# Rescheduling of the attention, shared-expert and first-gather stages across engines, and a split final row sum with Pool helping

A Trainium2 kernel in raw Bass, reviewed for correctness before it was run.

## The reference

~~~python
import jax, jax.numpy as jnp
from jax import lax
import numpy as np
D_MODEL = 1024
BATCH = 1
SEQ = 512
DEPTH = 1
CHUNK = 64
D_MIX = D_MODEL
D_GMLP = D_MIX // 2
GMLP_GROUPS = 4
GMLP_GROUP_DIM = D_GMLP // GMLP_GROUPS
GMLP_BLOCK = 128
D_SB = D_MIX - D_GMLP
SB_HEADS = 8
SB_HEAD_DIM = D_SB // SB_HEADS
SB_QBLOCK = 128
N_EXPERTS = 64
TOP_K = 8
N_GROUPS = 8
TOPK_GROUPS = 4
D_EXPERT = D_MODEL // 4
D_SHARED = D_EXPERT
ROUTED_SCALE = 2.5
EPS = 1e-6
D_IN = 2 * D_GMLP + 3 * D_SB
kernel_name = 'hybrid_gmlp_stickbreak_moe_block'
def rmsnorm(x, g):
    xf = x.astype(jnp.float32)
    y = xf * lax.rsqrt(jnp.mean(xf * xf, axis=-1, keepdims=True) + EPS)
    return (y * g.astype(jnp.float32)).astype(x.dtype)
def layernorm(x, g, b):
    xf = x.astype(jnp.float32)
    mu = jnp.mean(xf, axis=-1, keepdims=True)
    var = jnp.mean(jnp.square(xf - mu), axis=-1, keepdims=True)
    y = (xf - mu) * lax.rsqrt(var + EPS)
    return (y * g.astype(jnp.float32) + b.astype(jnp.float32)).astype(x.dtype)
def gmlp_spatial_gating(u, v, ln_g, ln_b, w_s, b_s):
    B, S, _ = v.shape
    v = layernorm(v, ln_g, ln_b)
    i = jnp.arange(GMLP_BLOCK)
    mask = (i[None, :] // CHUNK) <= (i[:, None] // CHUNK)
    w = jnp.where(mask, w_s, 0.0)
    vb = v.reshape(B, S // GMLP_BLOCK, GMLP_BLOCK, GMLP_GROUPS, GMLP_GROUP_DIM)
    mixed = jnp.einsum('gij,bnjgc->bnigc', w, vb) + b_s.T[None, None, :, :, None]
    return u * mixed.reshape(B, S, D_GMLP)
def stick_breaking_attention(q, k, v):
    S = q.shape[2]
    scale = SB_HEAD_DIM ** -0.5
    outs = []
    for blk in range(S // SB_QBLOCK):
        q0 = blk * SB_QBLOCK
        kv_len = q0 + SB_QBLOCK
        qb = q[:, :, q0:kv_len].astype(jnp.float32)
        kb = k[:, :, :kv_len].astype(jnp.float32)
        vb = v[:, :, :kv_len]
        z = jnp.einsum('bhqd,bhkd->bhqk', qb, kb) * scale
        t = q0 + jnp.arange(SB_QBLOCK)[:, None]
        s = jnp.arange(kv_len)[None, :]
        mask = s < t
        log_1mb = jnp.where(mask, jax.nn.log_sigmoid(-z), 0.0)
        between = lax.cumsum(log_1mb, axis=3, reverse=True) - log_1mb
        a = jnp.where(mask, jnp.exp(jax.nn.log_sigmoid(z) + between), 0.0)
        outs.append(jnp.einsum('bhqk,bhkd->bhqd', a.astype(vb.dtype), vb))
    return jnp.concatenate(outs, axis=2)
def route(h, w_router, router_bias):
    T = h.shape[0]
    scores = jax.nn.sigmoid(h.astype(jnp.float32) @ w_router.astype(jnp.float32))
    biased = scores + router_bias.astype(jnp.float32)
    grouped = biased.reshape(T, N_GROUPS, N_EXPERTS // N_GROUPS)
    group_score = lax.top_k(grouped, 2)[0].sum(-1)
    _, top_groups = lax.top_k(group_score, TOPK_GROUPS)
    group_mask = (top_groups[:, :, None] == jnp.arange(N_GROUPS)[None, None, :]).any(axis=1)
    expert_mask = jnp.repeat(group_mask, N_EXPERTS // N_GROUPS, axis=1)
    masked = jnp.where(expert_mask, biased, -jnp.inf)
    _, idx = lax.top_k(masked, TOP_K)
    w = jnp.take_along_axis(scores, idx, axis=1)
    w = w / jnp.sum(w, axis=-1, keepdims=True) * ROUTED_SCALE
    return jnp.einsum('tk,tke->te', w, jax.nn.one_hot(idx, N_EXPERTS, dtype=jnp.float32))
def moe_ffn(h, w_router, router_bias, w_gate, w_up, w_down, ws_gate, ws_up, ws_down):
    B, S, D = h.shape
    gates = route(h.reshape(B * S, D), w_router, router_bias).reshape(B, S, N_EXPERTS).astype(h.dtype)
    def per_seq(args):
        hs, gs = args
        g = jnp.einsum('sd,edf->sef', hs, w_gate)
        u = jnp.einsum('sd,edf->sef', hs, w_up)
        act = jax.nn.silu(g) * u * gs[:, :, None]
        return jnp.einsum('sef,efd->sd', act, w_down)
    routed = lax.map(per_seq, (h, gates))
    shared = (jax.nn.silu(h @ ws_gate) * (h @ ws_up)) @ ws_down
    return routed + shared
def setup_inputs(seed: int = 0) -> dict:
    key = jax.random.key(seed)
    ks = jax.random.split(key, 24)
    n = lambda k, shape, s: jax.random.normal(k, shape, jnp.float32) * s
    L, D, E, F = DEPTH, D_MODEL, N_EXPERTS, D_EXPERT
    return {
        'x': n(ks[0], (BATCH, SEQ, D), 1.0),
        'c': n(ks[1], (BATCH, D), 1.0),
        'w_ada': n(ks[2], (L, D, 6 * D), 0.5 * D ** -0.5),
        'b_ada': n(ks[3], (L, 6 * D), 0.02),
        'g_pre_mix': 1.0 + n(ks[4], (L, D), 0.02),
        'w_in': n(ks[5], (L, D, D_IN), D ** -0.5),
        'ln_sgu_g': 1.0 + n(ks[6], (L, D_GMLP), 0.02),
        'ln_sgu_b': n(ks[7], (L, D_GMLP), 0.02),
        'w_spatial': n(ks[8], (L, GMLP_GROUPS, GMLP_BLOCK, GMLP_BLOCK), GMLP_BLOCK ** -0.5),
        'b_spatial': 1.0 + n(ks[9], (L, GMLP_GROUPS, GMLP_BLOCK), 0.1),
        'g_branch': 1.0 + n(ks[10], (L, D_MIX), 0.02),
        'w_out': n(ks[11], (L, D_MIX, D), D_MIX ** -0.5),
        'g_post_mix': 1.0 + n(ks[12], (L, D), 0.02),
        'g_pre_ffn': 1.0 + n(ks[13], (L, D), 0.02),
        'w_router': n(ks[14], (L, D, E), D ** -0.5),
        'router_bias': n(ks[15], (L, E), 0.01),
        'w_gate': n(ks[16], (L, E, D, F), D ** -0.5),
        'w_up': n(ks[17], (L, E, D, F), D ** -0.5),
        'w_down': n(ks[18], (L, E, F, D), F ** -0.5),
        'ws_gate': n(ks[19], (L, D, D_SHARED), D ** -0.5),
        'ws_up': n(ks[20], (L, D, D_SHARED), D ** -0.5),
        'ws_down': n(ks[21], (L, D_SHARED, D), D_SHARED ** -0.5),
        'g_post_ffn': 1.0 + n(ks[22], (L, D), 0.02),
    }
def reference(x, c, w_ada, b_ada, g_pre_mix, w_in, ln_sgu_g, ln_sgu_b, w_spatial, b_spatial,
              g_branch, w_out, g_post_mix, g_pre_ffn, w_router, router_bias, w_gate, w_up,
              w_down, ws_gate, ws_up, ws_down, g_post_ffn):
    B, S, D = x.shape
    sc = jax.nn.silu(c)
    for l in range(DEPTH):
        mod = (sc @ w_ada[l] + b_ada[l])[:, None, :]
        sh1, sc1, ga1, sh2, sc2, ga2 = jnp.split(mod, 6, axis=-1)
        h = rmsnorm(x, g_pre_mix[l]) * (1.0 + sc1) + sh1
        proj = h @ w_in[l]
        uv = jax.nn.gelu(proj[..., :2 * D_GMLP])
        u, v = uv[..., :D_GMLP], uv[..., D_GMLP:]
        q, k, vv = jnp.split(proj[..., 2 * D_GMLP:], 3, axis=-1)
        to_heads = lambda t: t.reshape(B, S, SB_HEADS, SB_HEAD_DIM).transpose(0, 2, 1, 3)
        o_sb = stick_breaking_attention(to_heads(q), to_heads(k), to_heads(vv))
        o_sb = o_sb.transpose(0, 2, 1, 3).reshape(B, S, D_SB)
        o_g = gmlp_spatial_gating(u, v, ln_sgu_g[l], ln_sgu_b[l], w_spatial[l], b_spatial[l])
        mixed = jnp.concatenate([rmsnorm(o_g, g_branch[l, :D_GMLP]),
                                 rmsnorm(o_sb, g_branch[l, D_GMLP:])], axis=-1)
        x = x + ga1 * rmsnorm(mixed @ w_out[l], g_post_mix[l])
        h = rmsnorm(x, g_pre_ffn[l]) * (1.0 + sc2) + sh2
        y = moe_ffn(h, w_router[l], router_bias[l], w_gate[l], w_up[l], w_down[l],
                    ws_gate[l], ws_up[l], ws_down[l])
        x = x + ga2 * rmsnorm(y, g_post_ffn[l])
    return x
_drawn_inputs = setup_inputs
def setup_inputs(seed=0):
    import zlib
    import numpy as np
    out = dict(_drawn_inputs(seed))
    spreads = {}
    factors = {'g_pre_mix': 3.143,
     'ln_sgu_g': 6.824,
     'ln_sgu_b': 7.047,
     'g_branch': 4.027,
     'g_post_mix': 3.784,
     'g_post_ffn': 8.0}
    for name, (base, spread) in spreads.items():
        noise = np.random.default_rng([zlib.crc32(name.encode()), seed]).standard_normal(out[name].shape)
        drawn = base * np.exp(spread * noise) if base else spread * noise
        out[name] = __import__('jax').numpy.asarray(drawn.astype(out[name].dtype))
    for name, factor in factors.items():
        out[name] = (out[name] * factor).astype(out[name].dtype)
    return out
~~~

## The kernel before

This version passed the check below.

Parts that the change does not touch are left out, as marked.

~~~python
from contextlib import ExitStack
import concourse.bass as bass
from concourse import mybir
F32 = mybir.dt.float32
F32R = mybir.dt.float32r
BF16 = mybir.dt.bfloat16
I32 = mybir.dt.int32
U32 = mybir.dt.uint32
ALU = mybir.AluOpType
ACT = mybir.ActivationFunctionType
AX_X = mybir.AxisListType.X
P = 128
D = 1024
T = 512
TT = T // P
KD = D // P
KH = KD // 2
WO_RING = 3
DG = 512
GROUPS = 4
HEADS = 8
HD = 64
CHUNK = 64
E = 64
TOPK = 8
EG = 8
EPG = E // EG
TOPG = 4
F = 256
KF = F // P
SCALE_ROUTED = 2.5
EPS = 1e-6
NEG = -1.0e30
CAP = 40.0
BANK = 512
OVER = TOPK * T // P
COLS = E + OVER + 2
VC = 6
BIG_ROW = 1 << 17
POOL_K = 2
def block_kernel(nc, x, c, w_ada, b_ada, g_pre_mix, w_in, ln_sgu_g, ln_sgu_b, w_spatial, b_spatial,
                 g_branch, w_out, g_post_mix, g_pre_ffn, w_router, router_bias, w_gate, w_up,
                 w_down, ws_gate, ws_up, ws_down, g_post_ffn, out):
    with ExitStack() as ctx:
        def sem(name):
            return ctx.enter_context(nc.semaphore(name))
# ... lines 47 to 49 left out
        KB = 1024
        raw = at("raw", [P, 2, 3, 2048], F32, 0)
        whi = at("whi", [P, 2, 3, 2048], F32R, 48 * KB)
        wlo = at("wlo", [P, 2, 3, 2048], F32R, 96 * KB)
        yall = at("yall", [P, TT, 9, D], F32, 0)
        ada = [at("ada0", [P, 2, D], F32, 0), at("ada1", [P, 2, D], F32, 8 * KB),
               at("ada2", [P, 2, D], F32, 136 * KB)]
# ... lines 57 to 88 left out
        hg = at("hg", [P, KD, P], F32, 160 * KB)
        hthi = at("hthi", [P, KD, P], F32R, 164 * KB)
        htlo = at("htlo", [P, KD, P], F32R, 168 * KB)
        ysb = at("ysb", [P, D], F32, 172 * KB)
# ... lines 93 to 118 left out
        negmask = at("negmask", [P, P], BF16, small0 + 1024)
        wsp = at("wsp", [P, GROUPS, P], F32, small0 + 1280)
        sq = at("sq", [P, T], F32, small0 + 1280)
        wspt = at("wspt", [P, GROUPS, P], F32, small0 + 3328)
        ident = small("ident", [P, P], F32)
        identb = small("identb", [P, P], BF16)
# ... lines 125 to 142 left out
        gb = small("gb", [P, KD], F32)
        bsp = small("bsp", [P, GROUPS], F32)
        rb = small("rb", [P, E], F32)
        wr = at("wr", [P, KD, E], F32, 190 * KB)
# ... lines 147 to 179 left out
        ps = ctx.enter_context(nc.psum_tensor("ps", [P, 8 * BANK], F32))
        def bank(b, n=1):
            return ps[:, b * BANK:(b + n) * BANK]
        h_rows = nc.dram_tensor("h_rows", [T, D], F32, kind="Internal").ap()
        y_rows = nc.dram_tensor("y_rows", [9 * T, D], F32, kind="Internal").ap()
# ... lines 185 to 218 left out
        h1_dve = sem("h1_dve")
        wsp_tr = sem("wsp_tr")
        wsp_ok = sem("wsp_ok")
        proj_mm = sem("proj_mm")
        proj_ev = sem("proj_ev")
# ... lines 224 to 252 left out
        ssg_ok = sem("ssg_ok")
        sact_ok = sem("sact_ok")
        sat_tr = sem("sat_tr")
        sat_ev = sem("sat_ev")
# ... lines 257 to 273 left out
        onehot_ok = sem("onehot_ok")
        idx_mm = sem("idx_mm")
        idx_ok = sem("idx_ok")
        gather_go = sem("gather_go")
        scatter_go = sem("scatter_go")
        gathered = sem("gathered")
        ht_tr = sem("ht_tr")
        hthi_ok = sem("hthi_ok")
        htlo_ok = sem("htlo_ok")
        gu_mm = sem("gu_mm")
        silu_ok = sem("silu_ok")
        act_ok = sem("act_ok")
        at_tr = sem("at_tr")
        acthi_ok = sem("acthi_ok")
        actlo_ok = sem("actlo_ok")
        dn_mm = sem("dn_mm")
        y_ok = sem("y_ok")
        idxs_ok = sem("idxs_ok")
        scattered = sem("scattered")
        v_loop = sem("v_loop")
        y_in = [sem(f"y_in{t}") for t in range(TT)]
        ysum_ok = sem("ysum_ok")
        out_ok = sem("out_ok")
        out_done = sem("out_done")
        ada_v = w_ada.rearrange("(p k) n -> p k n", k=KD)
        win_v = w_in.rearrange("(p k) n -> p k n", k=KD)
        wo_v = w_out.rearrange("(k p) n -> p k n", p=P)
        wg_v = w_gate.rearrange("e (p k) f -> e p (k f)", k=KD)
        wu_v = w_up.rearrange("e (p k) f -> e p (k f)", k=KD)
        wd_v = w_down.rearrange("e (p k) n -> e p (k n)", k=KF)
        y_v = y_rows.rearrange("(r t p) n -> t p r n", r=9, p=P)
        SC1, SH1, GA1, SC2, SH2, GA2 = 1, 0, 2, 4, 3, 5
        def ada_slot(n):
            slots = [m % 3 if m < 9 else m % 2 for m in range(n + 1)]
            same = [m for m in range(n + 1) if slots[m] == slots[n]]
            return slots[n], len(same), same[-2] if len(same) > 1 else None
        CHUNKS = [SC1, SH1, GA1, SC2, SH2, GA2]
        COLG = [DG, 0, 2 * DG, 2 * DG + 512, 2 * DG + 1024]
        PIECES = 2 * len(COLG)
        H1_BANK = [0, 1, 2, 3, 4, 5, 6, 4]
        H2_BANK = [6, 2, 0, 4]
        SH_BANK = [3, 0, 1, 3]
        ZOFF = {3: 0, 2: 512, 0: 896, 1: 1024}
        ZW = {t: P * (t + 1) for t in range(TT)}
        AOFF = {j: ZOFF[TT - 1 - j] for j in range(TT)}
        AW = {j: T - P * j for j in range(TT)}
        ST_X, ST_VS, ST_V, ST_G, ST_S, ST_O = range(6)
        def part(tile, slot, piece, c0, c1):
            if isinstance(slot, int):
                return tile[:, slot, piece, c0:c1]
            return tile[:, bass.ds(slot, 1), piece, c0:c1].rearrange("p s f -> p (s f)")
        def pair_out(ac, A, ct):
            ac.wait_ge(o_mm, 2 * ct + 2)
            if ct >= 1:
                ac.wait_ge(ss_mm, ct)
            A(sq[:, :], bank(6), ACT.Square)
            A(mixhi[1][:, ct, :], bank(6), ACT.Copy, scale=gb[:, 4 + ct:5 + ct]).then_inc(o_ev, 1)
        block = ctx.enter_context(nc.Block())
        @block.sync
        def _(sp):
            sp.dma_start(c_col[:, :], c.rearrange("(p k) -> p k", k=KD)).then_inc(c_in, 16)
            for n in range(4 * len(CHUNKS)):
# ... lines 336 to 380 left out
                    freed(1 + t)
                    load_piece(2, 0, w_in_sem[0], t)
                sp.wait_ge(sdn_ev, t + 1)
                sp.dma_start(y_rows[8 * T + t * P:8 * T + (t + 1) * P, :], ysh[t % 2][:, :])\
                  .then_inc(ysh_out[t % 2], 16)
            load(3, 1, w_in_sem[1], lambda p_: freed(4 + p_))
            with sp.Fori(2, E // 2) as i:
                for s in range(2):
                    load(i * 2 + s, s, w_in_sem[s], lambda p_: freed(i * 6 + (3 * s - 5 + p_)))
            sp.wait_ge(over_ok, 1)
            n = sp.value_load(nover[0:1, 0:1], min_val=0, max_val=OVER)
            with sp.If(n > 0):
                with sp.Fori(0, n) as j:
                    e = sp.value_load(eid[0:1, bass.ds(j, 1)], min_val=0, max_val=E - 1)
                    load(e, 0, wx_in, lambda p_: freed(j * 3 + (3 * (E - 1) + 1 + p_)))
            sp.wait_ge(scattered, n * 16 + 16 * E)
            for t in range(TT):
                if t == 0:
                    sp.wait_ge(ysh_out[0], 16 * TT // 2)
                    sp.wait_ge(ysh_out[1], 16 * TT // 2)
                sp.dma_start(yall[:, t], y_v[t]).then_inc(y_in[t], 16)
            for t in range(TT):
                sp.wait_ge(out_ok, t + 1)
                sp.dma_start(out[t * P:(t + 1) * P, :], xs[:, t, :]).then_inc(out_done, 16)
            sp.wait_ge(out_done, 16 * TT)
        @block.gpsimd
        def _(gp):
            step = [0]
            def then(ins):
                step[0] += 1
                ins.then_inc(pool_step, 1)
                gp.wait_ge(pool_step, step[0])
            last_row, last_routed = gp.to_reg(T - 1), gp.to_reg(TOPK * T - 1)
            def pick(tile, op, fill, pattern, mult, base_=0):
                return gp.affine_select(out=tile, in_=tile, compare_op=op, fill=fill, base=base_,
                                        pattern=pattern, channel_multiplier=mult)
            gp.memset(ones[:, :], 1.0)
            gp.memset(onesb[:, :], 1.0)
            gp.memset(ident[:, :], 0.0)
            gp.memset(identb[:, :], 0.0)
            gp.memset(negmask[:, :], 0.0)
# ... lines 422 to 452 left out
            for j in range(2 * KD):
                gp.wait_ge(wohi_ok, j + 1)
                cols = slice((j % 2) * 512, (j % 2 + 1) * 512)
                gp.tensor_tensor(wolo[:, j // 2, cols], woraw[:, j % WO_RING], wohi[:, j // 2, cols].bitcast(F32),
                                 ALU.subtract).then_inc(wolo_ok, 1)
            gp.wait_ge(o_mm, HEADS)
            gp.wait_ge(a_ok, HEADS)
            gp.dma_start(wsgu[:, 0], ws_gate.rearrange("(p k) f -> p k f", k=KD)).then_inc(wsgu_in, 16)
            gp.dma_start(wsgu[:, 1], ws_up.rearrange("(p k) f -> p k f", k=KD)).then_inc(wsgu_in, 16)
# ... lines 462 to 513 left out
            gp.wait_ge(over_ok, 1)
            n = gp.value_load(nover[0:1, 0:1], min_val=0, max_val=OVER)
            with gp.If(n > 0):
                with gp.Fori(0, n) as j:
                    e = gp.value_load(eid[0:1, bass.ds(j, 1)], min_val=0, max_val=E - 1)
                    gp.tensor_tensor(posb[:, :, bass.ds(j + E, 1)].rearrange("p t b -> p (t b)"),
                                     posb[:, :, bass.ds(e, 1)].rearrange("p t b -> p (t b)"),
                                     offs[:, bass.ds(j, 1)].to_broadcast([P, TT]), ALU.add)
                    gp.tensor_copy(vtab[:, :, bass.ds(j + E, 1), :].rearrange("p t b v -> p t (b v)"),
                                   vtab[:, :, bass.ds(e, 1), :].rearrange("p t b v -> p t (b v)"))
            gp.sem_inc(fill_ok, 1)
            one(3, 1, 1, 2)
            with gp.Fori(2, E // 2) as i:
                for s in range(2):
                    one(i * 2 + s, s, s, 2)
            with gp.If(n > 0):
                with gp.Fori(E, n + E) as b:
                    one(b, b % 2, 0, 2)
            scatter(n + (E - 2))
            scatter(n + (E - 1))
        @block.scalar
        def _(ac):
            A = nc.scalar.activation
            step = [0]
            def then(ins):
                step[0] += 1
                ins.then_inc(a_step, 1)
                ac.wait_ge(a_step, step[0])
            def load(dst, src):
                ac.dma_start(dst, src).then_inc(vec_in, 16)
            def load_row(dst, src):
                ac.dma_start(dst, src).then_inc(row_in, 16)
            load(bsc[:, :], b_ada[SC1 * D:(SC1 + 1) * D].rearrange("(p k) -> p k", k=KD))
            load(bsh[:, :], b_ada[SH1 * D:(SH1 + 1) * D].rearrange("(p k) -> p k", k=KD))
            load(gpm[:, :], g_pre_mix.rearrange("(p k) -> p k", k=KD))
            load(wsp[:, :, :], w_spatial.rearrange("g i j -> i g j"))
            with nc.allow_non_contiguous_dma(reason="two short vectors by column"):
                load(gb[:, :], g_branch.rearrange("(k p) -> p k", p=P))
                load(bsp[:, :], b_spatial.rearrange("g i -> i g"))
            ac.wait_ge(c_in, 16)
            A(sc_col[:, :], c_col[:, :], ACT.Silu).then_inc(sc_ok, 1)
# ... lines 555 to 565 left out
            for t in range(TT):
                A(z1[:, t].rearrange("p k q -> p q k"), xs[:, t, :].rearrange("p (q k) -> p q k", k=KD),
                  ACT.Copy, scale=rs[:, ST_X, t:t + 1]).then_inc(z_ok, 1)
            def piece_high(i):
                ac.wait_ge(win_in[i % 2], 16 * (i // 2 + 1))
                if i >= 2:
                    ac.wait_ge(proj_mm, 4 * (i - 1))
                A(wphi[:, i % 2], wraw[:, i % 2], ACT.Copy).then_inc(wphi_ok, 1)
            ac.wait_ge(ab_ok, 1)
            for k in range(KD):
# ... lines 576 to 582 left out
            def evacuate(g):
                for m in range(4):
# ... lines 585 to 590 left out
                    elif g == 2:
                        ins = A(qt[:, m, :], src, ACT.Copy, scale=HD ** -0.5)
                    elif g == 3:
                        ins = A(kt[:, m, :], src, ACT.Copy)
                    else:
                        ins = A(vv[:, m, :], src, ACT.Copy)
                    ins.then_inc(proj_ev, 1)
            def gated_out(k):
                ac.wait_ge(og_tr, k + 1)
                A(mixhi[0][:, k, :], bank(4 + k % 2), ACT.Copy, scale=gb[:, k:k + 1]).then_inc(og_ev, 1)
            piece_high(1)
            piece_high(2)
# ... lines 603 to 635 left out
            evacuate(4)
            for h in range(HEADS + 1):
                if h < HEADS:
                    ac.wait_ge(z_mm, h + 1)
                    if h >= 2:
# ... lines 641 to 643 left out
                if h >= 1:
                    g = h - 1
                    ac.wait_ge(att_tr, g + 1)
                    if g >= 2:
                        ac.wait_ge(o_mm, g - 1)
                    A(at_sb[:, g % 2, :], ps[:, 3 * BANK:3 * BANK + 1280], ACT.Copy).then_inc(a_ok, 1)
                if h < HEADS:
                    for n in (2 * h, 2 * h + 1):
                        ac.wait_ge(wo_in[n % WO_RING], 16 * (n // WO_RING + 1))
                        A(wohi[:, n // 2, (n % 2) * 512:(n % 2 + 1) * 512], woraw[:, n % WO_RING], ACT.Copy)\
                            .then_inc(wohi_ok, 1)
                if h >= 3 and h % 2 == 1:
# ... lines 656 to 658 left out
            def shared_silu(t):
                ac.wait_ge(sgu_mm, t + 1)
                if t >= 1:
                    ac.wait_ge(sact_ok, t)
                A(sg[:, :], bank(SH_BANK[t])[:, 0:F], ACT.Silu).then_inc(ssg_ok, 1)
            def shared_evac(t):
                ac.wait_ge(sat_tr, t + 1)
                if t >= 2:
                    ac.wait_ge(sdn_mm, t - 1)
                A(sht[:, t % 2], bank(6)[:, 0:F].rearrange("p (k q) -> p k q", k=KF), ACT.Copy)\
                    .then_inc(sat_ev, 1)
            def shared_rows(t):
                ac.wait_ge(sdn_mm, t + 1)
                if t >= 2:
                    ac.wait_ge(ysh_out[t % 2], 16)
                A(ysh[t % 2][:, :], bank(4, 2), ACT.Copy).then_inc(sdn_ev, 1)
            def high(b, wslot, rslot, piece, landed):
                ac.wait_ge(*landed)
                A(part(whi, wslot, piece, 0, 2048), raw[:, rslot, piece, :], ACT.Copy).then_inc(hi_ok, 1)
            def branch_g(t):
                ac.wait_ge(wo_mm, t + 1)
# ... lines 680 to 684 left out
                b0 = (t % 2) * 4
                A(o_sb[:, t % 2, :], bank(b0, 2), ACT.Copy, scale=rs[:, ST_G, t:t + 1]).then_inc(wo_a, 1)
            def squares_s(t):
                ac.wait_ge(wo_o, t + 1)
# ... lines 689 to 692 left out
            def rows_out(t):
                ac.wait_ge(h2_tr, t + 1)
                A(h2t[:, :, t * P:(t + 1) * P], bank(H2_BANK[t], 2).rearrange("p (k q) -> p k q", k=KD), ACT.Copy)\
                    .then_inc(h2_ev, 1)
            for t in range(TT):
# ... lines 698 to 703 left out
                    take_root(ST_O, t - 1, t)
                squares_s(t)
                take_root(ST_S, t, t + 1)
                if t == TT - 1:
                    rows_out(1)
                    rows_out(2)
                squares_o(t)
            take_root(ST_O, TT - 1, TT)
            shared_silu(0)
            high(0, 0, 0, 0, (w_in_sem[0][0], 16))
            rows_out(TT - 1)
            ac.wait_ge(lg_mm, 1)
            A(scores[:, :, :], ps[:, 2 * BANK:2 * BANK + TT * E].rearrange("p (t e) -> p t e", t=TT),
              ACT.Sigmoid).then_inc(sig_ok, 1)
            high(0, 0, 0, 1, (w_in_sem[0][1], 16))
            shared_evac(0)
            shared_silu(1)
            shared_rows(0)
            shared_evac(1)
            high(0, 0, 0, 2, (w_in_sem[0][2], 16))
            shared_silu(2)
            shared_rows(1)
            shared_evac(2)
            shared_silu(3)
            shared_rows(2)
            shared_evac(3)
            ac.wait_ge(ht_tr, 1)
            A(hthi[:, :, :], bank(0, 2).rearrange("p (k q) -> p k q", k=KD), ACT.Copy).then_inc(hthi_ok, 1)
            shared_rows(3)
            def silu(b):
                ac.wait_ge(gu_mm, b + 1)
                A(sg[:, :], bank(2)[:, 0:F], ACT.Silu).then_inc(silu_ok, 1)
            def ht_high(b):
                ac.wait_ge(ht_tr, b + 1)
                A(hthi[:, :, :], bank(0, 2).rearrange("p (k q) -> p k q", k=KD), ACT.Copy).then_inc(hthi_ok, 1)
            def y_out(b):
                ac.wait_ge(scattered, b * 16)
                A(ysb[:, :], bank(4, 2), ACT.Copy).then_inc(y_ok, 1)
            def one(b, wslot, rslot, landed, first):
                high(b, wslot, rslot, 0, landed[0])
                high(b, wslot, rslot, 1, landed[1])
                if first == 1:
                    ac.wait_ge(gu_mm, b)
                    A(sg[:, :], bank(2)[:, 0:F], ACT.Silu).then_inc(silu_ok, 1)
                else:
                    silu(b - 1)
                ht_high(b)
                if first >= 2:
                    ac.wait_ge(dn_mm, b - 1)
                high(b, wslot, rslot, 2, landed[2])
                if first == 2:
                    A(ysb[:, :], bank(4, 2), ACT.Copy).then_inc(y_ok, 1)
                if first > 2:
                    y_out(b - 2)
# ... lines 758 to 775 left out
            for t in range(TT):
                ac.wait_ge(ysum_ok, t + 1)
                A(junk[:, :], yall[:, t, 0, :], ACT.Square, accum_out=stat[:, ST_S, t:t + 1]).then_inc(sumsq, 1)
                take_root(ST_S, t, t + 1)
        @block.tensor
        def _(pe):
# ... lines 782 to 829 left out
            def mix(g):
                if g >= 2:
                    pe.wait_ge(og_ok, g - 1)
                mm(bank(4 + g % 2), wspt[:, g, :], v_sb[:, :, g * P:(g + 1) * P], start=True, stop=True)\
                    .then_inc(mixed_mm, 1)
            def gated_tr(k):
# ... lines 836 to 843 left out
            pe.wait_ge(vec_in, 16 * 6)
            for g in range(GROUPS):
                ins = transpose(bank(4)[:, g * P:(g + 1) * P], wsp[:, g, :])
            ins.then_inc(wsp_tr, 1)
            project(2)
            project(3)
# ... lines 850 to 852 left out
            modulation_row(3)
            pe.wait_ge(wsp_ok, 1)
            pe.wait_ge(vn_ok, 1)
            mix(0)
# ... lines 857 to 861 left out
            modulation_row(4)
            pe.wait_ge(og_ok, GROUPS)
            gated_tr(0)
            gated_tr(1)
# ... lines 866 to 873 left out
            def scores_mm(h):
# ... lines 875 to 884 left out
                ins.then_inc(z_mm, 1)
            def weights_tr(h):
                pe.wait_ge(att_ok, h + 1)
                if h >= 1:
# ... lines 889 to 894 left out
                ins.then_inc(att_tr, 1)
            def values_mm(h):
                r0, ct = HD * (h % 2), h // 2
                pe.wait_ge(a_ok, h + 1)
                if h % 2 == 0 and h >= 2:
                    pe.wait_ge(o_lo, ct)
                for j in range(TT):
                    ins = mm(bank(6)[r0:r0 + HD, j * P:T], vv[:, j, h * HD:(h + 1) * HD],
                             at_sb[:, h % 2, AOFF[j]:AOFF[j] + AW[j]], start=(j == 0), stop=(j == TT - 1),
                             skip_group_check=True)
                ins.then_inc(o_mm, 1)
            def squares_mm(ct):
                pe.wait_ge(o_ev, ct + 1)
                for t in range(TT):
                    ins = mm(ps[:, 7 * BANK + 4 * t + ct:7 * BANK + 4 * t + ct + 1], sq[:, t * P:(t + 1) * P],
                             ones[:, 0:1], start=True, stop=True)
                ins.then_inc(ss_mm, 1)
            for h in range(HEADS + 2):
                if h < HEADS:
                    scores_mm(h)
                if h >= 2:
                    values_mm(h - 2)
                if 1 <= h <= HEADS:
                    weights_tr(h - 1)
                if h >= 4 and h % 2 == 0:
                    squares_mm((h - 4) // 2)
            squares_mm(3)
            def out_proj(t):
                b0 = (t % 2) * 4
                if t == 0:
                    pe.wait_ge(wolo_ok, 2 * KD)
                    pe.wait_ge(o_lo, 4)
                if t == 1:
                    pe.wait_ge(rs_sb_ok, 1)
                if t >= 2:
                    pe.wait_ge(wo_o, t - 1)
                for br in range(2):
                    if t == 3 and br == 1:
                        pe.wait_ge(h2_ev, 1)
                    for hf in range(2):
                        for k in range(4):
                            for n, (m_, w) in enumerate(((mixhi, wohi), (mixhi, wolo), (mixlo, wohi))):
                                ins = mm(bank(b0 + 2 * br + hf), m_[br][:, k, t * P:(t + 1) * P],
                                         w[:, 4 * br + k, hf * 512:(hf + 1) * 512],
                                         start=(k == 0 and n == 0), stop=(k == 3 and n == 2))
                ins.then_inc(wo_mm, 1)
            def h2_transposes(t):
                pe.wait_ge(h2_ok, t + 1)
                pe.wait_ge(wo_o, (2, 3, 3, 4)[t])
                for k in range(KD):
                    ins = transpose(ps[:, H2_BANK[t] * BANK + k * P:H2_BANK[t] * BANK + (k + 1) * P],
                                    h2p[:, t % 2, k, :])
                ins.then_inc(h2_tr, 1)
            def router(t):
                pe.wait_ge(h2_ev, t + 1)
                for k in range(KD):
                    ins = mm(ps[:, 2 * BANK + t * E:2 * BANK + (t + 1) * E], h2t[:, k, t * P:(t + 1) * P],
                             wr[:, k, :], start=(k == 0), stop=(k == KD - 1))
                if t == TT - 1:
                    ins.then_inc(lg_mm, 1)
            def shared_up(t):
                if t == 3:
                    pe.wait_ge(sact_ok, 1)
                for k in range(KD):
                    ins = mm(bank(SH_BANK[t]), h2t[:, k, t * P:(t + 1) * P], wsgu[:, :, k, :],
                             start=(k == 0), stop=(k == KD - 1))
                ins.then_inc(sgu_mm, 1)
            def shared_tr(t):
                pe.wait_ge(sact_ok, t + 1)
                if t == 0:
                    pe.wait_ge(h2_ok, TT)
                for k in range(KF):
                    ins = transpose(bank(6)[:, k * P:(k + 1) * P], act_s[:, k, :])
                ins.then_inc(sat_tr, 1)
            def shared_down(t):
                pe.wait_ge(sat_ev, t + 1)
                if t >= 1:
                    pe.wait_ge(sdn_ev, t)
                for hf in range(2):
                    for k in range(KF):
                        ins = mm(bank(4 + hf), sht[:, t % 2, k, :], wsd[:, k, hf * 512:(hf + 1) * 512],
                                 start=(k == 0), stop=(k == KF - 1))
                ins.then_inc(sdn_mm, 1)
            def positions():
# ... lines 979 to 983 left out
                ins.then_inc(cnt_mm, 1)
            def indices(b):
                pe.wait_ge(onehot_ok, b + 1)
                for t in range(TT):
                    ins = mm(ps[:, 7 * BANK:7 * BANK + VC], s_onehot[:, t, :], vcur[:, t, :],
                             start=(t == 0), stop=(t == TT - 1))
                ins.then_inc(idx_mm, 1)
            def rows_in(b):
                pe.wait_ge(gathered, b * 16 + 16)
                for k in range(KD):
                    ins = transpose(ps[:, k * P:(k + 1) * P], hg[:, k, :])
                ins.then_inc(ht_tr, 1)
            def wpart(tile, slot, lo, n_, k):
                if n_ == 2:
# ... lines 998 to 1001 left out
            def gate_up(b, slot):
# ... lines 1003 to 1005 left out
                for k in range(KD):
                    hi, lo = wpart(whi, slot, 0, 2, k), wpart(wlo, slot, 0, 2, k)
                    mm(bank(2), hthi[:, k, :], hi, start=(k == 0), stop=False)
                    mm(bank(2), hthi[:, k, :], lo, start=False, stop=False)
                    ins = mm(bank(2), htlo[:, k, :], hi, start=False, stop=(k == KD - 1))
                ins.then_inc(gu_mm, 1)
# ... lines 1012 to 1029 left out
            def one(b, slot, prev, first):
                gate_up(b, slot)
                rows_in(b + 1)
                if first >= 1:
                    down(b - 1, prev, first == 1)
                indices(b + 2)
                acts_tr(b)
            out_proj(0)
            out_proj(1)
            out_proj(2)
            h2_transposes(0)
            out_proj(3)
            h2_transposes(1)
            h2_transposes(2)
            pe.wait_ge(h2_ev, 2)
            pe.wait_ge(wsgu_in, 32)
            shared_up(0)
            pe.wait_ge(wr_in, 16)
            router(0)
            router(1)
            router(2)
            h2_transposes(3)
            router(3)
            shared_tr(0)
            shared_up(1)
            pe.wait_ge(wsd_in, 16)
            shared_down(0)
            shared_tr(1)
            shared_up(2)
            positions()
            shared_down(1)
            shared_tr(2)
            indices(0)
            shared_up(3)
            indices(1)
            shared_down(2)
            shared_tr(3)
            rows_in(0)
            shared_down(3)
            for t in range(TT):
                ins = mm(ps[0:E, 6 * BANK:6 * BANK + 1], selb[:, t, :], onesb[:, 0:1],
                         start=(t == 0), stop=(t == TT - 1))
            ins.then_inc(count_mm, 1)
            one(0, 0, 1, 0)
            pe.wait_ge(ext_ok, 1)
            mm(ps[0:E, 6 * BANK + 1:6 * BANK + 2], ustrb[0:E, 0:E], extb[:, :], start=True, stop=True)
            mm(ps[0:1, 6 * BANK + 2:6 * BANK + 3], extb[:, :], onesb[0:E, 0:1], start=True, stop=True)\
                .then_inc(start_mm, 1)
            one(1, 1, 0, 1)
            pe.wait_ge(selx_ok, 1)
            mm(ps[0:1, 6 * BANK + 64:6 * BANK + 64 + OVER], iote[:, :], selx[:, :], start=True, stop=True)
            mm(ps[:, 6 * BANK + 128:6 * BANK + 128 + OVER], ones[0:E, :], jm[:, :], start=True, stop=True)\
                .then_inc(over_mm, 1)
            with pe.Fori(1, E // 2) as i:
                for s in range(2):
                    one(i * 2 + s, s, 1 - s, 2)
            pe.wait_ge(over_ok, 1)
            n = pe.value_load(nover[0:1, 0:1], min_val=0, max_val=OVER)
# ... lines 1088 to 1092 left out
        def _(v):
            V = nc.vector
# ... lines 1095 to 1115 left out
            v.wait_ge(sc_ok, 1)
            def weigh_piece(n):
                ch, q = n // 4, n % 4
                if q == 0 and ch >= 2:
# ... lines 1120 to 1144 left out
            for n in range(8):
                weigh_piece(n)
                if n == 2:
                    factor(ST_X, D)
# ... lines 1149 to 1187 left out
            for i in range(2, PIECES):
# ... lines 1189 to 1192 left out
                if i == 7:
                    mod_row(3, a2, 2, True)
                if i == 9:
                    mod_row(4, b2, 0, False)
                if i == 3:
                    v.wait_ge(proj_ev, 4)
                    then(V.tensor_scalar(nt[:, :], stat[:, ST_VS, :], -1.0 / DG, None, ALU.mult))
                    for t in range(TT):
                        ins = V.tensor_scalar(v_sb[:, t, :], v_sb[:, t, :], nt[:, t:t + 1], None, ALU.add)
                    ins.then_inc(vmean_ok, 1)
                if i == 7:
                    gate(0)
                    gate(1)
                if i == 8:
                    gate(2)
                    gate(3)
                if i == 9:
                    gated_low(0)
                    gated_low(1)
                piece_low(i)
                weigh_piece(2 * i + 4)
                weigh_piece(2 * i + 5)
                if i == 3:
                    v.wait_ge(wsp_tr, 1)
                    then(V.tensor_copy(wspt[:, :, :], bank(4).rearrange("p (g q) -> p g q", g=GROUPS)))
                    V.memset(wspt[CHUNK:P, :, 0:CHUNK], 0.0).then_inc(wsp_ok, 1)
                if i == 4:
                    factor(ST_V, DG)
                    for t in range(TT):
                        then(V.scalar_tensor_tensor(out=v_sb[:, t, :], in0=v_sb[:, t, :],
                                                    scalar=rs[:, ST_V, t:t + 1], in1=lng[:, :],
                                                    op0=ALU.mult, op1=ALU.mult))
                        ins = V.tensor_tensor(v_sb[:, t, :], v_sb[:, t, :], lnb[:, :], ALU.add)
                        ins.then_inc(vn_ok, 1) if t == TT - 1 else then(ins)
            gated_low(2)
            gated_low(3)
            mod_row(5, ga2, 3, False)
            factor(ST_G, DG)
            v.sem_inc(rs_g_ok, 1)
            def pair_low(ct):
                v.wait_ge(o_ev, ct + 1)
                low_out(1, ct, bank(6)).then_inc(o_lo, 1)
            v.wait_ge(restart_ok, 1)
            for h in range(HEADS):
                v.wait_ge(beta_ok, 2 * h + 2)
                then(V.tensor_tensor_scan(rest[:, h % 2, ::-1], rest[:, h % 2, ::-1], restart[:, ::-1], 1.0,
                                          ALU.mult, ALU.max))
                V.tensor_tensor(beta[:, h % 2, 0:1279], beta[:, h % 2, 0:1279], rest[:, h % 2, 1:1280], ALU.mult)\
                    .then_inc(att_ok, 1)
                if h >= 3 and h % 2 == 1:
                    pair_low((h - 3) // 2)
            pair_low(3)
            v.wait_ge(ss_mm, 4)
            then(V.tensor_reduce(stat[:, ST_X, :],
                                 ps[:, 7 * BANK:7 * BANK + 16].rearrange("p (t c) -> p t c", t=TT), AX_X, ALU.add))
# ... lines 1248 to 1278 left out
            second_norm(TT - 1)
            def shared_act(t):
                v.wait_ge(ssg_ok, t + 1)
                if t >= 1:
                    v.wait_ge(sat_tr, t)
                V.tensor_tensor(act_s[:, :, :].rearrange("p k q -> p q k"),
                                bank(SH_BANK[t])[:, F:2 * F].rearrange("p (q k) -> p q k", k=KF),
                                sg[:, :].rearrange("p (q k) -> p q k", k=KF), ALU.mult).then_inc(sact_ok, 1)
            v.sem_inc(lo_dve, 3)
            shared_act(0)
            v.wait_ge(sig_ok, 1)
            then(V.tensor_tensor(biased[:, :, :], scores[:, :, :],
# ... lines 1291 to 1309 left out
            then(V.tensor_scalar(gm[:, :, :], gm[:, :, :], float(TOPG), None, ALU.is_lt))
            shared_act(1)
            gmb = gm[:, :, :].unsqueeze(3).to_broadcast([P, TT, EG, EPG])
            then(V.tensor_tensor(masked[:, :, :].rearrange("p t (g e) -> p t g e", g=EG),
# ... lines 1314 to 1371 left out
            PER = 6
# ... lines 1373 to 1412 left out
            def ht_low(b):
                v.wait_ge(hthi_ok, b + 1)
                V.tensor_tensor(htlo[:, :, :], bank(0, 2).rearrange("p (k q) -> p k q", k=KD),
                                hthi[:, :, :].bitcast(F32), ALU.subtract).then_inc(htlo_ok, 1)
            def acts_split(b):
                v.wait_ge(at_tr, b + 1)
# ... lines 1419 to 1422 left out
            def rows_of(b):
                if not (isinstance(b, int) and b == 0):
                    v.wait_ge(scattered, b * 16)
                V.tensor_copy(idxs[:, :], col(destr, b)).then_inc(idxs_ok, 1)
            def one(b, wslot, rslot, first):
                if first >= 1:
                    low(b, wslot, rslot, 0)
                    low(b, wslot, rslot, 1)
                    times_up(b - 1)
                ht_low(b)
                tables(b + 1)
                onehot(b + 2)
                if first >= 1:
                    low(b, wslot, rslot, 2)
                    acts_split(b - 1)
                if first >= 2:
                    rows_of(b - 2)
            onehot(0)
            for s in range(2):
                v.wait_ge(h2_out[s], 16 * TT // 2)
            shared_act(2)
            tables(0)
            onehot(1)
            shared_act(3)
            one(0, 0, 0, 0)
            over_count()
            one(1, 1, 1, 1)
            over_select()
            one(2, 0, 0, 2)
            over_tables()
            one(3, 1, 1, 2)
            v.wait_ge(fill_ok, 1)
            with v.Fori(2, E // 2) as i:
                for s in range(2):
                    one(i * 2 + s, s, s, 2)
            n = v.value_load(nover[0:1, 0:1], min_val=0, max_val=OVER)
            with v.If(n > 0):
                with v.Fori(E, n + E) as b:
                    one(b, b % 2, 0, 2)
            times_up(n + (E - 1))
            acts_split(n + (E - 1))
            rows_of(n + (E - 2))
            rows_of(n + (E - 1))
            for t in range(TT):
                v.wait_ge(y_in[t], 16)
                for r in range(1, 9):
                    ins = V.tensor_tensor(yall[:, t, 0, :], yall[:, t, 0, :], yall[:, t, r, :], ALU.add)
                    ins.then_inc(ysum_ok, 1) if r == 8 else then(ins)
                factor(ST_S, D, t, t + 1)
                then(V.scalar_tensor_tensor(out=yall[:, t, 0, :], in0=yall[:, t, 0, :], scalar=rs[:, ST_S, t:t + 1],
                                            in1=ga2[:, :], op0=ALU.mult, op1=ALU.mult))
                V.tensor_tensor(xs[:, t, :], xs[:, t, :], yall[:, t, 0, :], ALU.add).then_inc(out_ok, 1)
_INS = ['x', 'c', 'w_ada', 'b_ada', 'g_pre_mix', 'w_in', 'ln_sgu_g', 'ln_sgu_b', 'w_spatial', 'b_spatial',
        'g_branch', 'w_out', 'g_post_mix', 'g_pre_ffn', 'w_router', 'router_bias', 'w_gate', 'w_up',
        'w_down', 'ws_gate', 'ws_up', 'ws_down', 'g_post_ffn']
def kernel(**inputs):
    import numpy as _np
    import concourse.bacc as _bacc
    from concourse import mybir as _mybir
    from concourse.bass_utils import run_bass_kernel_spmd as _run
    nc = _bacc.Bacc("TRN2", target_bir_lowering=False, num_devices=1)
    arrays, args = {}, []
    for name in _INS:
        a = _np.ascontiguousarray(inputs[name])
        a = a.reshape(a.shape[1:])
        arrays[f"in_{name}_dram"] = a
        args.append(nc.dram_tensor(f"in_{name}_dram", a.shape, _mybir.dt.from_np(a.dtype),
                                   kind="ExternalInput").ap())
    args.append(nc.dram_tensor("out_0_dram", (T, D), _mybir.dt.float32, kind="ExternalOutput").ap())
# ... lines 1492 to 1495 left out
~~~

## The change

The change shortens stalls between engines. In attention, TensorE transposes the next head's weights before multiplying the previous head's values, and the layernorm of the gating input no longer waits behind two modulation pieces. The shared expert gets a new PSUM bank rotation, so that expert 0's gathered rows can be transposed into banks 0 and 1, and their high part taken, while the shared expert is still running. At the end, each token tile's nine rows arrive as three DMAs with their own semaphores, and Pool adds the middle three while VectorE adds the rest.

~~~diff
--- before.py
+++ after.py
@@ -290,9 +290,10 @@
         y_ok = sem("y_ok")
         idxs_ok = sem("idxs_ok")
         scattered = sem("scattered")
         v_loop = sem("v_loop")
-        y_in = [sem(f"y_in{t}") for t in range(TT)]
+        y_in = [sem(f"y_in{t}_{g}") for t in range(TT) for g in range(3)]
+        ypool_ok = sem("ypool_ok")
         ysum_ok = sem("ysum_ok")
         out_ok = sem("out_ok")
         out_done = sem("out_done")
         ada_v = w_ada.rearrange("(p k) n -> p k n", k=KD)
@@ -311,9 +312,9 @@
         COLG = [DG, 0, 2 * DG, 2 * DG + 512, 2 * DG + 1024]
         PIECES = 2 * len(COLG)
         H1_BANK = [0, 1, 2, 3, 4, 5, 6, 4]
         H2_BANK = [6, 2, 0, 4]
-        SH_BANK = [3, 0, 1, 3]
+        SH_BANK = [3, 1, 3, 2]
         ZOFF = {3: 0, 2: 512, 0: 896, 1: 1024}
         ZW = {t: P * (t + 1) for t in range(TT)}
         AOFF = {j: ZOFF[TT - 1 - j] for j in range(TT)}
         AW = {j: T - P * j for j in range(TT)}
@@ -397,9 +398,10 @@
             for t in range(TT):
                 if t == 0:
                     sp.wait_ge(ysh_out[0], 16 * TT // 2)
                     sp.wait_ge(ysh_out[1], 16 * TT // 2)
-                sp.dma_start(yall[:, t], y_v[t]).then_inc(y_in[t], 16)
+                for g in range(3):
+                    sp.dma_start(yall[:, t, 3 * g:3 * g + 3], y_v[t][:, 3 * g:3 * g + 3]).then_inc(y_in[3 * t + g], 16)
             for t in range(TT):
                 sp.wait_ge(out_ok, t + 1)
                 sp.dma_start(out[t * P:(t + 1) * P, :], xs[:, t, :]).then_inc(out_done, 16)
             sp.wait_ge(out_done, 16 * TT)
@@ -530,8 +532,12 @@
                 with gp.Fori(E, n + E) as b:
                     one(b, b % 2, 0, 2)
             scatter(n + (E - 2))
             scatter(n + (E - 1))
+            for t in range(TT):
+                gp.wait_ge(y_in[3 * t + 1], 16)
+                then(gp.tensor_tensor(yall[:, t, 3], yall[:, t, 3], yall[:, t, 4], ALU.add))
+                gp.tensor_tensor(yall[:, t, 3], yall[:, t, 3], yall[:, t, 5], ALU.add).then_inc(ypool_ok, 1)
         @block.scalar
         def _(ac):
             A = nc.scalar.activation
             step = [0]
@@ -720,16 +726,16 @@
             shared_silu(1)
             shared_rows(0)
             shared_evac(1)
             high(0, 0, 0, 2, (w_in_sem[0][2], 16))
+            shared_rows(1)
             shared_silu(2)
-            shared_rows(1)
+            ac.wait_ge(ht_tr, 1)
+            A(hthi[:, :, :], bank(0, 2).rearrange("p (k q) -> p k q", k=KD), ACT.Copy).then_inc(hthi_ok, 1)
             shared_evac(2)
             shared_silu(3)
             shared_rows(2)
             shared_evac(3)
-            ac.wait_ge(ht_tr, 1)
-            A(hthi[:, :, :], bank(0, 2).rearrange("p (k q) -> p k q", k=KD), ACT.Copy).then_inc(hthi_ok, 1)
             shared_rows(3)
             def silu(b):
                 ac.wait_ge(gu_mm, b + 1)
                 A(sg[:, :], bank(2)[:, 0:F], ACT.Silu).then_inc(silu_ok, 1)
@@ -911,12 +917,12 @@
                 ins.then_inc(ss_mm, 1)
             for h in range(HEADS + 2):
                 if h < HEADS:
                     scores_mm(h)
+                if 1 <= h <= HEADS:
+                    weights_tr(h - 1)
                 if h >= 2:
                     values_mm(h - 2)
-                if 1 <= h <= HEADS:
-                    weights_tr(h - 1)
                 if h >= 4 and h % 2 == 0:
                     squares_mm((h - 4) // 2)
             squares_mm(3)
             def out_proj(t):
@@ -952,10 +958,8 @@
                              wr[:, k, :], start=(k == 0), stop=(k == KD - 1))
                 if t == TT - 1:
                     ins.then_inc(lg_mm, 1)
             def shared_up(t):
-                if t == 3:
-                    pe.wait_ge(sact_ok, 1)
                 for k in range(KD):
                     ins = mm(bank(SH_BANK[t]), h2t[:, k, t * P:(t + 1) * P], wsgu[:, :, k, :],
                              start=(k == 0), stop=(k == KD - 1))
                 ins.then_inc(sgu_mm, 1)
@@ -1054,18 +1058,18 @@
             shared_up(1)
             pe.wait_ge(wsd_in, 16)
             shared_down(0)
             shared_tr(1)
-            shared_up(2)
             positions()
             shared_down(1)
+            indices(0)
+            shared_up(2)
+            indices(1)
+            rows_in(0)
             shared_tr(2)
-            indices(0)
             shared_up(3)
-            indices(1)
             shared_down(2)
             shared_tr(3)
-            rows_in(0)
             shared_down(3)
             for t in range(TT):
                 ins = mm(ps[0:E, 6 * BANK:6 * BANK + 1], selb[:, t, :], onesb[:, 0:1],
                          start=(t == 0), stop=(t == TT - 1))
@@ -1209,22 +1213,22 @@
                 if i == 9:
                     gated_low(0)
                     gated_low(1)
                 piece_low(i)
-                weigh_piece(2 * i + 4)
-                weigh_piece(2 * i + 5)
-                if i == 3:
-                    v.wait_ge(wsp_tr, 1)
-                    then(V.tensor_copy(wspt[:, :, :], bank(4).rearrange("p (g q) -> p g q", g=GROUPS)))
-                    V.memset(wspt[CHUNK:P, :, 0:CHUNK], 0.0).then_inc(wsp_ok, 1)
                 if i == 4:
                     factor(ST_V, DG)
                     for t in range(TT):
                         then(V.scalar_tensor_tensor(out=v_sb[:, t, :], in0=v_sb[:, t, :],
                                                     scalar=rs[:, ST_V, t:t + 1], in1=lng[:, :],
                                                     op0=ALU.mult, op1=ALU.mult))
                         ins = V.tensor_tensor(v_sb[:, t, :], v_sb[:, t, :], lnb[:, :], ALU.add)
                         ins.then_inc(vn_ok, 1) if t == TT - 1 else then(ins)
+                weigh_piece(2 * i + 4)
+                weigh_piece(2 * i + 5)
+                if i == 3:
+                    v.wait_ge(wsp_tr, 1)
+                    then(V.tensor_copy(wspt[:, :, :], bank(4).rearrange("p (g q) -> p g q", g=GROUPS)))
+                    V.memset(wspt[CHUNK:P, :, 0:CHUNK], 0.0).then_inc(wsp_ok, 1)
             gated_low(2)
             gated_low(3)
             mod_row(5, ga2, 3, False)
             factor(ST_G, DG)
@@ -1439,11 +1443,11 @@
                     rows_of(b - 2)
             onehot(0)
             for s in range(2):
                 v.wait_ge(h2_out[s], 16 * TT // 2)
-            shared_act(2)
             tables(0)
             onehot(1)
+            shared_act(2)
             shared_act(3)
             one(0, 0, 0, 0)
             over_count()
             one(1, 1, 1, 1)
@@ -1463,10 +1467,15 @@
             acts_split(n + (E - 1))
             rows_of(n + (E - 2))
             rows_of(n + (E - 1))
             for t in range(TT):
-                v.wait_ge(y_in[t], 16)
-                for r in range(1, 9):
+                for r in (1, 2, 3, 6, 7, 8):
+                    if r == 1:
+                        v.wait_ge(y_in[3 * t], 16)
+                    if r == 3:
+                        v.wait_ge(ypool_ok, t + 1)
+                    if r == 6:
+                        v.wait_ge(y_in[3 * t + 2], 16)
                     ins = V.tensor_tensor(yall[:, t, 0, :], yall[:, t, 0, :], yall[:, t, r, :], ALU.add)
                     ins.then_inc(ysum_ok, 1) if r == 8 else then(ins)
                 factor(ST_S, D, t, t + 1)
                 then(V.scalar_tensor_tensor(out=yall[:, t, 0, :], in0=yall[:, t, 0, :], scalar=rs[:, ST_S, t:t + 1],
~~~

## The check

The check is the build for the chip, then a run in the instruction-level simulator with its race detector on. The run must end, and the outputs must be finite and agree with the reference within bounds. The ways it can end:

A. it passes
B. a data race: two accesses to the same memory (SBUF, PSUM or DRAM) that nothing orders, a PSUM bank conflict among them
C. a semaphore race: a wait that different increments can meet, or an increment or clear that is not ordered with a wait and can change what the wait sees
D. deadlock or hang: instructions wait on each other for ever, whether the build finds the cycle, the simulator stops, or the run times out
E. NaN or inf turns up in an output or on the way
F. wrong values: finite, but they differ from the reference by more than the check allows
G. a read of memory that was never written or still holds another tile's data, or an access out of bounds
H. the build refuses the kernel: no space, an operand or instruction that the hardware rules do not allow, or a check of the builder such as low-precision accumulation
I. the chip stops the program with an error

## The review, before the run

**Shared-expert banks, `SH_BANK = [3, 1, 3, 2]`.**
- `shared_up(1)` writes bank 1. Its last reader was `rows_out(2)`, and `router(2)` has already waited `h2_ev >= 3`.
- `shared_up(2)` reuses bank 3. `shared_tr(0)` waited `sact_ok >= 1`, which also covers the Silu read through `ssg_ok`. The deleted wait in `shared_up` was therefore redundant.
- `shared_up(3)` writes bank 2, which held the router logits. The sigmoid read precedes `sig_ok`, then the routing on VectorE, then `onehot(0)`. `indices(0)` waits `onehot_ok >= 1` before this matmul. If the hidden body of `positions()` also uses bank 2, the same chain covers its reader.
- `gate_up(0)` reuses bank 2 after `shared_tr(3)` waited `sact_ok >= 4`.

**Early `rows_in(0)`.** It writes banks 0 and 1. Bank 1's shared data was consumed before `shared_tr(1)` passed `sact_ok >= 2`, and bank 0 was free after `h2_ev` 3. Under the old banks, `shared_up(2)` would still have been live in bank 1; it now sits in bank 3. `one(0)` reaches `rows_in(1)` only after `gate_up(0)`.

**Deadlock walk of the shared section.**
- ScalarE `shared_rows(1)` needs `sdn_mm` 2, and `shared_down(1)` precedes `indices(0)`.
- `tables(0)` needs `idx_mm` 1 and `onehot(1)` follows it. Neither now waits on `shared_act(2)`, so `indices(1)` is reachable.
- ScalarE waits `ht_tr >= 1` after `shared_silu(2)`. `rows_in(0)` comes before `shared_tr(2)` and needs only the gather.
- `shared_tr(2)` needs `sact_ok` 3, from `shared_act(2)`, which needs `ssg_ok` 3, already issued.
- `shared_down(2)` needs `sdn_ev` 2 and `sat_ev` 3. `shared_rows(2)` needs the first `ysh_out[0]`, which SP sends after `sdn_ev` 1. No cycle appears.
- Bank 6 is guarded each time, because `shared_down(t)` waits `sat_ev >= t + 1`.

**Attention order.** `weights_tr(h-1)` waits `att_ok >= h`. Its partly hidden guard under `if h >= 1` should be `a_ok`, the same count that `values_mm(h-2)` waits for.
- At h=3, ScalarE's `pair_out(0)` needs `o_mm` 2, given by `values_mm(1)` in that trip.
- At h=4, `weights_tr(3)` needs `att_ok` 4, which VectorE issues before `pair_low(0)`. `values_mm(2)` then gets `o_lo` 1.
- The `at_sb` slot is still protected by `ac.wait_ge(o_mm, g - 1)`.

**Layernorm before `weigh_piece(12)` and `weigh_piece(13)`.** `factor(ST_V, DG)` needs ScalarE's statistic, whose inputs were ready at i=3. This could hang only if something that ScalarE needed first waited, directly or through another engine, on `weigh_piece(12)` or `weigh_piece(13)`. The squares' own wait is for `vmean_ok`, and that looks unlikely, but the SP lines and what ScalarE runs before the squares are hidden.

**Final sum.**
- `y_in[3 * t + g]` matches the construction order: 12 semaphores, each incremented once by 16.
- Destination and source are both [128, 3, 1024].
- VectorE adds 1, 2, 3, 6, 7, 8, and Pool folds 4 and 5 into 3, so all nine rows count once.
- Pool waits for group 1. Its in-place second add follows the `pool_step` wait in `then`. VectorE waits `ypool_ok >= t + 1`, four increments for four tiles.
- Aliasing of `yall` with the expert weights is still fenced by `sp.wait_ge(scattered, n * 16 + 16 * E)`.
- The changed association is harmless fp32 rounding.

**Least trust.** The early write of `hthi` at 164 KB deserves the least trust. It used to follow `shared_tr(3)`; now it can overlap `shared_up(3)`. If `h2t`, `wsgu` or `act_s` shared those bytes, that would be a race. `hg`, next to it, could already be written by the gather during `shared_up(3)` in the passing version, which suggests this region is outside the shared operands.

Two smaller doubts remain. Nine more semaphores are allocated; a rough count is near 140, against the 256 the Trainium skill's overview page gives. `pool_step` must also not be advanced inside Pool's dynamic loops.

Chances: A 0.77, B 0.07, C 0.02, D 0.06, E 0.01, F 0.02, G 0.01, H 0.03, I 0.01.

Forecast: A

## The result

The version passed the check.

## An earlier try

An earlier version of this change failed with a data race:

~~~text
PsumBankConflict: PSUM bank conflict (core 0): Activation READ(ps) and the earlier PE WRITE(ps) both use PSUM bank 1, partitions 0-31, and nothing orders them: the earlier instruction is PE instruction #1070 and engine Activation is only synchronized with PE instructions through #1058. Two engines may not access one 2048-byte PSUM bank within the same 32-partition quadrant at the same time, reads included and whether or not their bytes overlap (here partitions 0-127 on PE and 0-127 on Activation): the bank is one single-ported RAM per partition and the hardware does not arbitrate. On trn2 the NEFF runs to completion and NRT reports TRAINIUM_NC_ERROR_TYPE_PSUM_COLLISION (NRT_EXEC_COMPLETED_WITH_ERR, code 1004), a colliding read can return corrupted data and a colliding Activation or DVE write is mostly dropped; measured for every pairing of a PE write, an Activation read or write and a DVE read or write in one block, clean across quadrants and across banks. Order the two with a semaphore wait, or put them on different banks. (neuron-cc's scheduler fences such pairs, in a pass concourse does not run; Tile serializes the accesses to each PSUM bank.)
[cut]
~~~

From that version to this one:

~~~diff
--- before.py
+++ after.py
@@ -307,19 +307,19 @@
         def ada_slot(n):
             slots = [m % 3 if m < 9 else m % 2 for m in range(n + 1)]
             same = [m for m in range(n + 1) if slots[m] == slots[n]]
             return slots[n], len(same), same[-2] if len(same) > 1 else None
         CHUNKS = [SC1, SH1, GA1, SC2, SH2, GA2]
         COLG = [DG, 0, 2 * DG, 2 * DG + 512, 2 * DG + 1024]
         PIECES = 2 * len(COLG)
         H1_BANK = [0, 1, 2, 3, 4, 5, 6, 4]
         H2_BANK = [6, 2, 0, 4]
-        SH_BANK = [3, 0, 1, 3]
+        SH_BANK = [3, 1, 3, 2]
         ZOFF = {3: 0, 2: 512, 0: 896, 1: 1024}
         ZW = {t: P * (t + 1) for t in range(TT)}
         AOFF = {j: ZOFF[TT - 1 - j] for j in range(TT)}
         AW = {j: T - P * j for j in range(TT)}
         ST_X, ST_VS, ST_V, ST_G, ST_S, ST_O = range(6)
         def part(tile, slot, piece, c0, c1):
             if isinstance(slot, int):
                 return tile[:, slot, piece, c0:c1]
             return tile[:, bass.ds(slot, 1), piece, c0:c1].rearrange("p s f -> p (s f)")
@@ -953,20 +953,18 @@
                 ins.then_inc(h2_tr, 1)
             def router(t):
                 pe.wait_ge(h2_ev, t + 1)
                 for k in range(KD):
                     ins = mm(ps[:, 2 * BANK + t * E:2 * BANK + (t + 1) * E], h2t[:, k, t * P:(t + 1) * P],
                              wr[:, k, :], start=(k == 0), stop=(k == KD - 1))
                 if t == TT - 1:
                     ins.then_inc(lg_mm, 1)
             def shared_up(t):
-                if t == 3:
-                    pe.wait_ge(sact_ok, 1)
                 for k in range(KD):
                     ins = mm(bank(SH_BANK[t]), h2t[:, k, t * P:(t + 1) * P], wsgu[:, :, k, :],
                              start=(k == 0), stop=(k == KD - 1))
                 ins.then_inc(sgu_mm, 1)
             def shared_tr(t):
                 pe.wait_ge(sact_ok, t + 1)
                 if t == 0:
                     pe.wait_ge(h2_ok, TT)
                 for k in range(KF):
~~~

## Which parts matter

Each of these was run through the same check:

- the change without its part at lines 401 to 534 (from `sp.dma_start(yall[:, t], y_v[t]).then_inc(y_in[t], 16)`) of the kernel before: deadlocked ("DeadlockException: Deadlock detected! / simulate(): machine quiescent with 18 timeline(s) still parked — deadlock: /   core 0 I-1358: parked on DeviceAcquire { device: Engine { engine: Activation, component: WAIT_STAGE }, role: OTHER, parts: DeviceParts { mask: 65535, mode: 0 } }")
- the change without its part at lines 724 to 731 (from `shared_silu(2)`) of the kernel before: passed the check
- the change without its part at lines 1227 to 1468 (from `gated_low(2)`) of the kernel before: deadlocked ("DeadlockException: Deadlock detected! / simulate(): machine quiescent with 7 timeline(s) still parked — deadlock: /   core 0 I-1615: parked on SemWait { wait: SyncWait { sync_type: semaphore, id: 115, ant_name: Some("wplo_dve"), wait_mode: sem_ge_imm, wait_value: Some(4), wait_reg: None }, receive_overhead_ns: 12 }")

## Why

**Banks 0 and 1, the riskiest place.** `rows_in(0)` now runs between `indices(1)` and `shared_tr(2)` and writes both banks.
- Bank 1's previous user is `shared_up(1)`. Its readers are `shared_silu(1)` and `shared_act(1)`. `shared_tr(1)`, earlier on TensorE, has passed `pe.wait_ge(sact_ok, t + 1)` with value 2.
- Bank 0, in the printed lines, was last read by `rows_out(2)`. `router(2)` waited for `h2_ev` to reach 3.
- `shared_up(2)`, which may still be unread at that moment, now sits in bank 3.

**The earlier try decides this.** It had the same order with `SH_BANK = [3, 0, 1, 3]`. There `shared_up(2)` wrote bank 1, then `rows_in(0)` wrote bank 1. `shared_silu(2)` read bank 1 knowing only `sgu_mm >= 3`, and TensorE did not wait for that read.

The tool reports bank 1, Activation reading, PE instruction #1070, with Activation synchronized through #1058. The gap of 12 equals four `indices(1)` matmuls plus eight `rows_in(0)` transposes, if each call is one instruction and waits are not counted. That numbering rule is not shown, but no other unordered ScalarE read of bank 1 is visible there.

**The other rotated banks.**
- `shared_up(2)` in bank 3 follows `shared_tr(0)`, which waited `sact_ok >= 1`. The deleted wait for the same value added nothing.
- `shared_up(3)` in bank 2 overwrites the router logits. The sigmoid read leads through `sig_ok` and the routing to `onehot(0)`, and `indices(0)` waits `onehot_ok` 1 before it.
- `gate_up(0)` takes bank 2 after `shared_tr(3)` waited `sact_ok` 4.

**Progress in the shared section.** In code order, VectorE has `tables(0)`, `onehot(1)`, `shared_act(2)`. TensorE has `indices(0)`, `shared_up(2)`, `indices(1)`, `rows_in(0)`. ScalarE has `shared_silu(2)`, then its `ht_tr` wait. The index chain therefore waits on neither `shared_act(2)` nor `ht_tr`.

A slip that would close a cycle has two parts: `shared_act(2)` before `onehot(1)`, and the `ht_tr` wait before `shared_silu(2)`. `rows_in(0)` would then stand behind `onehot(1)`, `onehot(1)` behind the silu, and the silu behind `rows_in(0)` (not run).

**`hthi` written early.** The full version passes with it. The run without lines 724 to 731 passes too, so the early copy is optional for correctness, and the later copy is also in time.

**Final sum.** SP increments `y_in[3 * t + g]` once each. Pool folds rows 4 and 5 into row 3 after `y_in[3 * t + 1]`, with `then` ordering its two adds. VectorE waits `ypool_ok` to `t + 1` before row 3 and skips 4 and 5.

In the run without lines 401 to 534, SP again sends one DMA per tile on `y_in[t]`, and Pool's program ends at `scatter(n + (E - 1))`. VectorE still waits for `ypool_ok`, and ScalarE's last loop waits for `ysum_ok`. This is a missing increment, not a cycle. Looping over all of `range(1, 9)` on VectorE would count rows 4 and 5 twice (not run).

**Attention and layernorm.** In trip h, `weights_tr(h-1)` needs `att_ok` h. VectorE gives that in its own trip h-1, before any `pair_low` of that trip. The `at_sb` slot keeps `ac.wait_ge(o_mm, g - 1)`.

**What is not settled.** Neither the attention swap nor the layernorm move was run alone. The run without lines 1227 to 1468 keeps the deletion of `weigh_piece(2 * i + 4)`, its partner and the `wsp_ok` block, but not their new place. Pieces 8 to 23 are then never weighed and `wsp_ok` never rises. The same run also takes back the move of `shared_act(2)` and VectorE's part of the final sum. The missing `wsp_ok` alone explains a deadlock, so the run says nothing about the move itself; why a wait on `wplo_dve` for 4 is the one printed lies in lines left out. Several wait lines, and the body of `positions()` with the banks it writes, are hidden as well.

## On a chip

The pass does not show that Pool's help shortens the tail. By the Trainium skill's SBUF page, a VectorE instruction with two SBUF inputs and a GpSimd instruction that reads SBUF take turns on one exclusive port, so the two sets of adds may partly serialize. No chip run is shown, so timing and agreement of values there are open.

## The review in hindsight

The forecast was right. The deciding step was the bank walk: "Under the old banks, `shared_up(2)` would still have been live in bank 1; it now sits in bank 3." That is the race the earlier try ran into, found by asking which bank is still unread when the early transposes write it. The walk of `tables(0)`, `onehot(1)` and the `ht_tr` wait was equally sound and is consistent with the pass.

The place it trusted least, the early write of `hthi`, was harmless. The full version passes with it, and a run without that part passes too. Its support there was an inference from the neighbouring `hg`, because the addresses of the shared operands are not visible; it said so with "suggests".

The layernorm move was left as "looks unlikely" to hang. The pass closes that for the whole version, though no run isolates it. The count of "near 140" semaphores was an estimate and was marked as rough.

## What to carry to other kernels

When a PSUM write is moved earlier in one engine's program, list every bank it touches and find, for each, the last reader or writer on every other engine and the wait that the moved write has passed by then. A reader that waits for its own producer is not thereby protected from the next writer; the earlier try failed in that way on bank 1. When a sum is split between engines, check that the added wait and its increments arrive together, since leaving out the supplying side hung the run.
